# A change to a kernel

A Trainium2 kernel in Tile. Each change is traced through the code before it is run; then its result is given, and at the end why.

## The inputs

From the reference program:

~~~python
D_MODEL = 1024
BATCH = 1
SEQ = 1024
DEPTH = 1
CHUNK = 64
D_MIX = D_MODEL
SSD_WIDTH = D_MIX // 2
ATTN_WIDTH = D_MIX - SSD_WIDTH
SSD_HEAD_DIM = 64
SSD_HEADS = SSD_WIDTH // SSD_HEAD_DIM
SSD_GROUPS = 2
SSD_HPG = SSD_HEADS // SSD_GROUPS
SSD_STATE = 128
SSD_CONV = 4
SSD_CHUNK = CHUNK
XBC_DIM = SSD_WIDTH + 2 * SSD_GROUPS * SSD_STATE
ATTN_HEAD_DIM = 64
ATTN_HEADS = ATTN_WIDTH // ATTN_HEAD_DIM
LEFT_CHUNKS = 8
BAND = (LEFT_CHUNKS + 1) * CHUNK
MAX_REL = 128
N_REL = 2 * MAX_REL + 1
FFN_DIM = 2816
FFN_CONV = 3
ADA_DIM = 6 * D_MODEL
IN_SIZES = (SSD_WIDTH, XBC_DIM, SSD_HEADS, ATTN_WIDTH, ATTN_WIDTH, ATTN_WIDTH)
IN_DIM = sum(IN_SIZES)
IN_SPLITS = [int(v) for v in np.cumsum(IN_SIZES)[:-1]]
EPS = 1e-6
kernel_name = "hymba_ssd_chunkattn_convffn_adaln"
_drawn_inputs = setup_inputs
def setup_inputs(seed: int = 0) -> dict:
    key = jax.random.key(seed)
    ks = jax.random.split(key, 24)
    f32 = jnp.float32
    nrm = lambda k, shape, sc: jax.random.normal(k, shape, f32) * sc
    u = jax.random.uniform(ks[10], (DEPTH, SSD_HEADS), f32)
    dt0 = jnp.exp(u * (jnp.log(0.1) - jnp.log(0.001)) + jnp.log(0.001))
    return {
        "x": nrm(ks[0], (BATCH, SEQ, D_MODEL), 1.0),
        "c": nrm(ks[1], (BATCH, D_MODEL), 1.0),
        "norm_mix_w": 1.0 + nrm(ks[2], (DEPTH, D_MODEL), 0.05),
        "w_ada": nrm(ks[3], (DEPTH, D_MODEL, ADA_DIM), 0.02),
        "b_ada": nrm(ks[4], (DEPTH, ADA_DIM), 0.02),
        "w_in": nrm(ks[5], (DEPTH, D_MODEL, IN_DIM), D_MODEL ** -0.5),
        "ssd_conv_w": nrm(ks[6], (DEPTH, SSD_CONV, XBC_DIM), SSD_CONV ** -0.5),
        "ssd_conv_b": nrm(ks[7], (DEPTH, XBC_DIM), 0.02),
        "dt_bias": dt0 + jnp.log(-jnp.expm1(-dt0)),
        "a_log": jnp.log(jax.random.uniform(ks[8], (DEPTH, SSD_HEADS), f32, 1.0, 16.0)),
        "d_skip": 1.0 + nrm(ks[9], (DEPTH, SSD_HEADS), 0.1),
        "ssd_norm_w": 1.0 + nrm(ks[11], (DEPTH, SSD_WIDTH), 0.05),
        "rel_bias": nrm(ks[12], (DEPTH, ATTN_HEADS, N_REL), 0.5),
        "w_out": nrm(ks[13], (DEPTH, D_MIX, D_MODEL), D_MIX ** -0.5),
        "norm_ffn_w": 1.0 + nrm(ks[14], (DEPTH, D_MODEL), 0.05),
        "w_up": nrm(ks[15], (DEPTH, D_MODEL, 2 * FFN_DIM), D_MODEL ** -0.5),
        "ffn_conv_w": nrm(ks[16], (DEPTH, FFN_CONV, 2 * FFN_DIM), FFN_CONV ** -0.5),
        "w_down": nrm(ks[17], (DEPTH, FFN_DIM, D_MODEL), FFN_DIM ** -0.5),
        "final_norm_w": 1.0 + nrm(ks[18], (D_MODEL,), 0.05),
    }
def setup_inputs(seed=0):
    import zlib
    import numpy as np
    out = dict(_drawn_inputs(seed))
    spreads = {}
    factors = {'norm_mix_w': 3.016,
     'ssd_conv_b': 7.607,
     'd_skip': 27.256,
     'ssd_norm_w': 4.061,
     'rel_bias': 3.727,
     'norm_ffn_w': 2.862}
    for name, (base, spread) in spreads.items():
        noise = np.random.default_rng([zlib.crc32(name.encode()), seed]).standard_normal(out[name].shape)
        drawn = base * np.exp(spread * noise) if base else spread * noise
        out[name] = __import__('jax').numpy.asarray(drawn.astype(out[name].dtype))
    for name, factor in factors.items():
        out[name] = (out[name] * factor).astype(out[name].dtype)
    return out
~~~

## The kernel

This version passes the check below. Parts that the changes do not touch are left out, as marked.

~~~python
from contextlib import ExitStack
import numpy as np
import concourse.bass as bass
import concourse.tile as tile
from concourse import mybir
from concourse.masks import make_identity
from concourse._compat import with_exitstack
F32 = mybir.dt.float32
F32R = mybir.dt.float32r
AF = mybir.ActivationFunctionType
ALU = mybir.AluOpType
PSUM = bass.MemoryType.PSUM
P = 128
D = 1024
# ... lines 15 to 28 left out
XS = (4, 6, 7, 7)
# ... lines 30 to 34 left out
SH_M, SC_M, G_M, SH_F, SC_F, G_F = (8 * i for i in range(6))
# ... lines 36 to 122 left out
def attention_plan(start=85850, slack=60, ahead=(0.72, 1.18)):
# ... lines 124 to 129 left out
    A = {128: 410, 256: 510, 384: 620, 512: 730, 640: 830}
# ... lines 131 to 214 left out
                    pl.add(("H",) + a, "A", H[w], [("T",) + a], pr + .01 * t, "pt", ("W",) + a)
                    pl.add(("L",) + a, "V", L[w], [("H",) + a], pr + .01 * t)
                    deps = [("L",) + a] + ([("W", p, g, h, t - 1)] if t else [])
                    if p >= 2:
                        deps += [("VL", p, 2, k) for k in range(g + 1)]
                    pl.add(("W",) + a, "PE", sum(2 * max(111, (c + 32) / 2.4) for c in cols), deps, pr + .01 * t - .005,
                           "pv" if t == 0 else None, ("Y", p, g, h))
                deps = []
                if g == 0 and p:
                    deps = [("m", p) if p > 1 else ("m", 1)]
                pl.add(("C", p, g, h), "A", 590, [("W",) + a], pr - .1)
                pl.add(("Y", p, g, h), "V", 690, [("C", p, g, h)] + deps, pr - .1)
                for r in range(4):
                    i = 4 * g + r
                    last = max(t for t, bank in enumerate(BANKS[g]) if any(r in key_rows(g, j) for j in bank))
                    pl.add(("PF", p, i, h), "D", 0, [("T", p, g, h, last)])
    for p in (2, 3):
        for hh in range(2):
            pl.add(("VH", p, 2, hh), "A", 600, [("W", p - 2, 1, h, 4) for h in range(2)], 4 * p - 5, at=start + 7000)
            pl.add(("VL", p, 2, hh), "V", 690, [("VH", p, 2, hh)], 4 * p - 5)
    for n in range(7):
        deps = ([], [("m", 0)], [("VL", 2, 2, 0), ("VL", 2, 2, 1)], [("VL", 3, 2, 0), ("VL", 3, 2, 1)])[n] if n < 4 else [
            ("X", 2, 7, 0), ("X", 2, 7, 1)]
        pl.add(("mload", n), "D", 8000 if n < 2 else 7000 if n < 4 else 9000, deps, at=start + 11000)
        pl.add(("m", n), "V", 1220, [("mload", n)], 90)
    return pl
@with_exitstack
def tile_block(ctx: ExitStack, tc: tile.TileContext, x, ccol, pk, w_ada, w_first, w_ft, w_z,
               w_out, w_up, w_down, bias, fnw, xt, out, dbg=None):
    nc = tc.nc
    V, A, T, G = (InOrder(tc, e) for e in (nc.vector, nc.scalar, nc.tensor, nc.gpsimd))
    def dump(name, ap):
        if dbg and name in dbg:
            nc.sync.dma_start(dbg[name], ap)
    def mm3(ps, lh, ll, rh, rl, start, stop, more=False):
        T.matmul(ps, lh, rh, start=start, stop=False, skip_group_check=more)
        T.matmul(ps, lh, rl, start=False, stop=False, skip_group_check=more)
        T.matmul(ps, ll, rh, start=False, stop=stop, skip_group_check=more)
    def split(hi, lo, src, ehi, elo, scale=None, at=None):
        if scale is not None:
            with tc.issue_after(at) if at else ExitStack():
                A.activation(hi, src, AF.Copy, scale=scale)
            V.scalar_tensor_tensor(lo, src, scale, f32(hi), op0=ALU.mult, op1=ALU.subtract)
            return
        i = A.activation(hi, src, AF.Copy) if ehi is A else ehi.tensor_copy(hi, src)
        return i, elo.tensor_tensor(lo, src, f32(hi), ALU.subtract)
    const = ctx.enter_context(tc.tile_pool(name="const", bufs=1))
    rw = ctx.enter_context(tc.tile_pool(name="rw", bufs=1, reuse_waits="tile"))
    es_l = ExitStack()
    wu = es_l.enter_context(tc.tile_pool(name="wu", bufs=2, reuse_waits="tile"))
    dram = ctx.enter_context(tc.tile_pool(name="dram", bufs=1, space=bass.MemoryType.DRAM))
    pkc = const.tile([P, KT + NFFN], F32, name="pkt")
    cc, pkt = pkc[:, 0:KT], pkc[:, KT:]
    pkr = const.tile([P, NPK - NFFN], F32, name="pkr")
    rows_ = rw.tile([P, 2, D], F32, tag="w0", name="rows")
    rowa, rowb = rows_[:, 0, :], rows_[:, 1, :]
    raws = rw.tile([P, 2, D], F32, tag="w1", name="raws")
    ident = const.tile([P, P], F32, name="ident")
    mhalf = const.tile([P, 8], F32, name="mhalf")
    modc = const.tile([P, 48], F32, name="modc")
    st1 = const.tile([P, 64], F32, name="st1")
    stc = [0]
    def stat(n=1):
        if stc[0] + n > 64:
            stc[0] = 0
        a = st1[:, stc[0]:stc[0] + n]
        stc[0] += n
        return a
    powd = []
    def rstd(ms, eps=EPS):
        n = ms.shape[-1]
        r = stat(n)
        G.tensor_scalar(ms, ms, eps, 1.0, op0=ALU.add, op1=ALU.mult)
        powd[:] = [G.tensor_tensor(r, ms, mhalf[:, 0:n], ALU.pow).ins]
        return r
    nc.sync.dma_start(pkc, ccol)
    make_identity(nc, ident)
    G.memset(mhalf, -0.5)
    G.memset(mhalf[:, 7:8], EPS)
    rawc = [0]
# ... lines 295 to 303 stand in the diff
    def cols_to_dram(cols, ps, t, d):
        T.matmul(ps, cols, ident, start=True, stop=True)
        A.activation(t, ps, AF.Copy)
        nc.sync.dma_start(d, t)
    wls = []
    def wu_pair(src, hieng, loeng):
        t = raw_tile()
        nc.sync.dma_start(t, src)
        wh = wu.tile([P, 1024], F32R, tag="wh", name="wh")
        if not wls:
            wls.append(wu.tile([P, 2, 1024], F32R, tag="w2", bufs=1, name="wl"))
        wl = wls[0][:, rawc[0] % 2, :]
        split(wh, wl, t, hieng, loeng)
        return wh, wl
    es_ht = ExitStack()
    htp = es_ht.enter_context(tc.tile_pool(name="htp", bufs=1, side="left", reuse_waits="tile"))
    hth, htl = ([htp.tile([P, 4, KT, P], F32R, tag=f"{n}{i}", name=f"h{n}{i}") for i in range(2)]
                for n in "HL")
    def ht(hh, kt):
        return hth[hh][:, :, kt, :], htl[hh][:, :, kt, :]
    def c4(ap):
        return ap.rearrange("p (a b) -> p a b", a=4)
    pad = ctx.enter_context(tc.tile_pool(name="pad", bufs=1, side="right"))
    pad.tile([P, 8], F32, name="pad")
    es_y = ExitStack()
    yp = es_y.enter_context(tc.tile_pool(name="yp", bufs=1, side="right"))
    es_at = ExitStack()
    qkp = es_at.enter_context(tc.tile_pool(name="qkp", bufs=12, side="right"))
    vp = es_at.enter_context(tc.tile_pool(name="vp", bufs=1, side="right"))
    es_p1 = ExitStack()
    psv = es_p1.enter_context(tc.tile_pool(name="psv", bufs=1, space=PSUM, reuse_waits="tile"))
    es_0 = ExitStack()
    s0 = es_0.enter_context(tc.tile_pool(name="s0", bufs=1, side="right"))
    ps0b = es_0.enter_context(tc.tile_pool(name="ps0b", bufs=1, space=PSUM, side="right"))
    es_0a = ExitStack()
    ps0 = es_0a.enter_context(tc.tile_pool(name="ps0", bufs=1, space=PSUM))
    def qk_tile(dt):
        return qkp.tile([P, 1024], dt, tag="qk", name="qk")
    amix2 = const.tile([P, 16], F32, name="amix")
    amix, am1 = amix2[:, 0:8], amix2[:, 8:16]
    bmix = const.tile([P, 8], F32, name="bmix")
    affn = const.tile([P, 8], F32, name="affn")
    bffn = const.tile([P, 8], F32, name="bffn")
    def mod_scale(dst, sc, nw, kt, n=1):
        t = stat(n)
        V.tensor_tensor(t, modc[:, sc + kt:sc + kt + n], pkt[:, B_ADA + sc + kt:B_ADA + sc + kt + n],
                        ALU.add)
        V.scalar_tensor_tensor(dst[:, kt:kt + n], t, 1.0, pkr[:, nw - NFFN + kt:nw - NFFN + kt + n],
                               op0=ALU.add, op1=ALU.mult)
    def mod_shift(dst, sh, kt, n=1):
        return V.tensor_tensor(dst[:, kt:kt + n], modc[:, sh + kt:sh + kt + n],
                        pkt[:, B_ADA + sh + kt:B_ADA + sh + kt + n], ALU.add)
    na2 = const.tile([P, 16], F32, name="na")
    na, ctmp = na2[:, 0:8], na2[:, 8:16]
    qk = {}
    vv = vp.tile([P, NT, 2, 2, 2, 64], F32R, name="v")
    def new_pair(p):
        names = ("kl", "kh", "q") if p == 1 else ("q", "kh", "kl")
        qk[p] = {n: [qk_tile(F32R) for _ in range(2)] for n in names}
    evs = []
    def ev_tile():
        return evs[-1]()
    def evac_steps(p, which, hh, ps):
        d = qk[p]
        c = slice(hh * 512, hh * 512 + 512)
        up, dn = slice(64, 128), slice(0, 64)
        def move(dst, o, src, r, sc):
            nc.sync.dma_start(f32(dst[o, c]), f32(src[r, sc]))
        if which == 0:
            q0, q1 = d["q"]
            lo = ev_tile()
            qc, lc = q0[:, c], lo
            A.activation(qc, ps, AF.Copy, scale=0.125)
            move(q1, up, q0, up, c)
            yield
            vi = V.scalar_tensor_tensor(lc, ps, 0.125, f32(qc), op0=ALU.mult, op1=ALU.subtract)
            move(q1, dn, lo, up, slice(0, 512))
            move(q0, up, lo, dn, slice(0, 512))
        else:
            (kh0, kh1), (kl0, kl1) = d["kh"], d["kl"]
# ... lines 384 to 403 left out
        st = s_tile()
# ... lines 405 to 410 left out
        return A.activation(dst, xt, AF.Square, scale=1.0 / 32.0, accum_out=ms)
# ... lines 412 to 419 left out
    def rstd_row():
        rrow.append(ps0.tile([P, 512], F32, tag="tp0", bufs=2, name="rrow"))
        for j in range(4):
            T.transpose(rrow[0][:, j * P:(j + 1) * P], xr[4 + j].to_broadcast([P, P]), ident)
# ... lines 424 to 435 left out
    def h_block(hh, kt, tps=None):
# ... lines 437 to 455 left out
    for st in range(NT):
        xts.append(qk_tile(F32))
    new_pair(0)
    def x_load(st):
        return nc.sync.dma_start(xts[st], x[st * P:(st + 1) * P, :])
    def x_square(st, eng):
        ms = stat()
        junk = (s0.tile([P, D], F32, tag="junk", name="junk") if eng is A
                else wu.tile([P, 1024], F32, tag="wh", name="xjunk"))
        if eng is A:
            norm_to(xts[st], junk, ms)
            if st > 3:
                A.activation(ms, ms, AF.Identity, bias=mhalf[:, 7:8])
        else:
            V.tensor_tensor_reduce(out=junk, in0=xts[st], in1=xts[st], scale=1.0 / D, scalar=EPS,
                                   op0=ALU.mult, op1=ALU.add, accum_out=ms)
        return ms
    rlast = []
    def x_rstd(ms):
        r = stat()
        with tc.issue_after(rlast[0]) if rlast else ExitStack():
            rlast[:] = [G.tensor_tensor(r, ms, mhalf[:, 0:1], ALU.pow).ins]
        return r
    def x_scale(st, r, eng, c=slice(0, D)):
# ... lines 480 to 490 left out
    for st in range(4):
        xl3 = x_load(st)
# ... lines 493 to 509 left out
    def row_c(j):
        V.tensor_copy(rowa[:, 512 * j:512 * j + 512], crow[j])
    adw = wu.tile([P, 2, 1024], F32, tag="w2", bufs=1, name="adat2")
    md_t = [wu.tile([P, 1024], F32, tag="wh", name="adat"), adw[:, 0, :]]
    md_p = stat(4)
    for n, t in enumerate(md_t):
        for j in range(2):
            c = slice(512 * j, 512 * j + 512)
            with tc.issue_after(xl3.ins):
                ml = nc.sync.dma_start(t[:, c], w_ada[(SC_M, SH_M)[n]][:, c])
    def mod_dot(k):
        n, j = divmod(k, 2)
        t = md_t[n][:, 512 * j:512 * j + 512]
        V.tensor_tensor_reduce(out=t, in0=t, in1=crow[j], scale=1.0, scalar=0.0,
                               op0=ALU.mult, op1=ALU.add, accum_out=md_p[:, k:k + 1])
        if k == 1:
            for j in range(2):
                V.scalar_tensor_tensor(amix[:, 0:1], md_p[:, j:j + 1], pkt[:, NMIX:NMIX + 1],
                                       amix[:, 0:1] if j else am1[:, 0:1], op0=ALU.mult, op1=ALU.add)
    row_c(0)
    first, rest = slice(0, 256), slice(256, D)
    rs = []
    for st in range(4):
        ms = x_square(st, A)
        if st == 3:
            mod_dot(0)
        V.tensor_scalar(ms, ms, EPS, None, op0=ALU.add)
        rs.append(x_rstd(ms))
        if st == 0:
            row_c(1)
        if st < 2:
            x_scale(st, rs[st], V)
    for st in (2, 3):
        x_scale(st, rs[st], A, first)
    x_scale(2, rs[2], A, rest)
    def first_qk(acc, n, hh, kts, js=slice(0, 4)):
        w = slice(n * P, (n + 1) * P)
        for kt in kts:
            mm3(c4(acc)[:, js], wsh[:, kt, w], ws_lo(kt)[:, w], *(t[:, js] for t in ht(hh, kt)),
                kt == 0 and js.start == 0, kt == KT - 1, hh == 0)
    def first_v(vps, hh, kts, bs=range(4)):
        for b in bs:
            for kt in kts:
                mm3(vps[b], hth[hh][:, b, kt, :], htl[hh][:, b, kt, :], wsh[:, kt, 256:768],
                    ws_lo(kt)[:, 256:768], kt == 0, kt == KT - 1)
    def evac_v(vps, hh, b):
        o = vv[:, 4 * hh + b].rearrange("p q h s d -> p (q h) s d")
        split(o[:, :, 0, :], o[:, :, 1, :], vps[b][:, 0:256].rearrange("p (a d) -> p a d", d=64), A, V)
        V.tensor_copy(xts[2 + hh][:, 256 * b:256 * b + 256], vps[b][:, 256:512])
    def mods_first():
        for k in (1, 2, 3):
            mod_dot(k)
        return V.scalar_tensor_tensor(bmix[:, 0:1], md_p[:, 2:3], pkt[:, B_ADA + SH_M:B_ADA + SH_M + 1],
                                      md_p[:, 3:4], op0=ALU.add, op1=ALU.add), ml.ins
    be = []
    def bias_early():
        for h in range(2):
            t = rowb[:, 512 * h:512 * h + 512]
            with tc.issue_after(xload.ins):
                nc.sync.dma_start(t, bias[h][:, 128:640])
            G.memset(t[0:64, 448:512], -1e30)
            be.append(t)
    xr = {}
    for hh in range(2):
        accs = [ps0.tile([P, 512], F32, tag="acc0", bufs=2, name="acc0") for n in range(2)]
        vps = [psv.tile([P, 512], F32, tag=t, bufs=1, name="vps") for t in ("acc", "pv")]
        vps += [ps0b.tile([P, 512], F32, tag="acc0", bufs=2, name="vps") for n in range(2)]
        split_at = KT - (1, 4)[hh]
        evs.append(lambda: s0.tile([P, D], F32R, tag="junk", name="evl")[:, 0:512])
        tail = range(split_at, KT)
        for kt in range(KT):
            if hh == 0:
                if kt == 0:
                    bm, ml = mods_first()
                else:
                    at = last_lo.ins if kt == 1 else wlo.ins
                    mod_col(SC_M + kt, wu.tile([P, 1024], F32, tag="wh", name="adat"), at, ml)
                    mod_col(SH_M + kt, adw[:, kt % 2, :], last_lo.ins if kt == 2 else at, ml)
                    V.scalar_tensor_tensor(amix[:, kt:kt + 1], modc[:, SC_M + kt:SC_M + kt + 1],
                                           pkt[:, NMIX + kt:NMIX + kt + 1], am1[:, kt:kt + 1],
# ... lines 590 to 595 stand in the diff
                    (A.activation(wsh[:, kt, :], t, AF.Copy) if kt else V.tensor_copy(wsh[:, kt, :], t))
                with tc.issue_after(bm.ins):
                    wlo = V.tensor_tensor(ws_lo(kt), t, f32(wsh[:, kt, :]), ALU.subtract)
# ... lines 599 to 606 stand in the diff
                for k in ((1, 2, 3), (4, 5), (6, 7))[kt]:
                    with tc.issue_after(vlast) if k == 1 else ExitStack():
                        hb = h_block(1, k)
                    if k == 3:
                        wpin = hb
                    mpin = [hb[1].ins]
            if hh == 0 and kt == 0:
                x_scale(3, rs[3], A, rest)
            if hh == 0 and kt < KT - 1:
                tps = h_tp(0, kt + 1)
            if hh == 0 and kt == 0:
                warm_up(WARM[5])
# ... lines 619 to 625 stand in the diff
                    for k in range(4):
                        with tc.issue_after(xload.ins):
                            xload = nc.sync.dma_start(xts[4 + k], xt[k])
                        if k == 1:
                            bias_early()
                    with tc.issue_after(xload.ins):
                        nc.sync.dma_start(pkr, pk)
            if kt < split_at:
                for n in range(2):
                    first_qk(accs[n], n, hh, (kt,))
                first_v(vps, hh, (kt,))
        T.on, T.last = True, None
        if hh == 0:
            steps = h_steps(0)
            V.on = A.on = True
            V.last = A.last = None
            for b in range(4):
                first_v(vps, 0, tail, (b,))
                if b == 2:
                    rstd_row()
                    next(steps)
                evac_v(vps, 0, b)
                if b > 1:
                    next(steps)
            vlast = V.last
            for n in range(2):
                first_qk(accs[n], n, 0, tail)
                evac_qk(0, n, 0, accs[n])
            V.on = A.on = False
        else:
            for n in range(2):
                first_qk(accs[n], n, 1, tail)
                mpin.append(evac_qk(0, n, 1, accs[n]).ins)
            es_0a.close()
            ps1 = es_p1.enter_context(tc.tile_pool(name="ps1", bufs=1, space=PSUM,
                                                   reuse_waits="tile"))
            for b in range(4):
                first_v(vps, 1, tail, (b,))
                if b == 0:
                    s00 = [score_half(0, 0, h) for h in BOTH]
                evac_v(vps, 1, b)
        T.on = False
    es_0.close()
    with tc.issue_after(mpin[-1]):
        V.tensor_scalar(pkr[:, SNW:SCW], pkr[:, SNW:SCW], 512.0 ** 0.5, None, op0=ALU.mult)
    pp = es_at.enter_context(tc.tile_pool(name="pp", bufs=8, side="right", reuse_waits="tile"))
    bp = es_at.enter_context(tc.tile_pool(name="bp", bufs=3, side="right", reuse_waits="tile"))
    ptp = es_at.enter_context(tc.tile_pool(name="ptp", bufs=1, side="right", reuse_waits="tile"))
    evp = es_at.enter_context(tc.tile_pool(name="evp", bufs=1, side="right", reuse_waits="tile"))
    evs.append(lambda: evp.tile([P, 512], F32R, tag="ev", name="ev"))
    pst = es_p1.enter_context(tc.tile_pool(name="pst", bufs=1, space=PSUM, side="right",
                                           reuse_waits="tile"))
    ya = yp.tile([P, NT, 512], F32, tag="y", name="ya")
    for hh in range(2):
        nc.sync.dma_start(ya[:, 4 * hh:4 * hh + 4, 256:512], c4(xts[2 + hh]))
    pt = ptp.tile([P, 6, 512], F32R, name="pt")
    ptc = [0]
    def p_tile():
        return pp.tile([P, 640], F32, tag="p", name="p")
    def tp_tile():
        return pst.tile([P, 512], F32, tag="tp", bufs=2, name="tp")
    class Weighted:
        def __init__(self, p, g, h):
            self.at = p, g, h
            self.left, self.parts, self.pv = sum(map(len, BANKS[g])), {}, None
        def turn(self, t):
            p, g, h = self.at
            tps, used = tp_tile(), 0
            for j in BANKS[g][t]:
                for r in key_rows(g, j):
                    c = (j - max(0, 4 * g + r - 4)) * P
                    T.transpose(tps[:, used:used + P], probs[p, 4 * g + r, h][:, c:c + P], ident)
                    used += P
            k = ptc[0] % 3
            ptc[0] += 1
            self.parts[t] = pt[:, 2 * k, 0:used], pt[:, 2 * k + 1, 0:used], tps[:, 0:used]
        def high(self, t):
            hi, lo, tps = self.parts[t]
            A.activation(hi, tps, AF.Copy)
        def low(self, t):
# ... lines 706 to 736 left out
    def conv_silu(ft, dst):
        if ft == 4:
            ps = rowb
        else:
            if ft == 6:
                ps = early["s"]
            else:
                wh, wl = wu_pair(w_ft[ft], A, V)
                ps = s_tile()
                gemm_ft(wh, wl, [ps[:, 0:512], ps[:, 512:1024]])
        w = [pkr[:, SCW + 4 * ft + j:SCW + 4 * ft + j + 1] for j in range(4)]
        A.activation(dst, ps, AF.Identity, scale=w[3], bias=pkr[:, SCB + ft:SCB + ft + 1])
# ... lines 749 to 765 left out
        off, st, pt_ = 640 - n, st_[p, i, h], probs[p, i, h]
# ... lines 767 to 783 left out
        A.activation(pv_, pv_, AF.Exp, scale=-1.0, bias=nm, accum_out=rs)
# ... lines 785 to 832 left out
        kt, k = divmod(j, 3)
# ... lines 834 to 854 left out
    def do_mload(n):
        if n < 4:
# ... lines 857 to 859 left out
            nc.sync.dma_start(t, w_ada[mod_[n][2]].rearrange("p (a b) -> p a b", a=NT))
        else:
            mod_[n] = qk_tile(F32), rowa, todo.pop(0)
            nc.sync.dma_start(mod_[n][0], w_ada[mod_[n][2]])
# ... lines 864 to 932 left out
    for ft in range(4):
        xt = bcp.tile([P, S], F32, tag="rm", bufs=2, name="xst")
        conv_mods(5 + ft, conv_silu(ft, xt))
        for hh in range(2):
# ... lines 937 to 940 left out
            A.activation(xs[:, 4 * hh:4 * hh + 4, ft * P:(ft + 1) * P],
# ... lines 942 to 997 left out
        for kt in range(KT):
# ... lines 999 to 1112 left out
    for st in range(NT):
# ... lines 1114 to 1119 left out
        if st in (0, 1, 2, 3):
# ... lines 1121 to 1126 left out
        if st in (4, 5):
# ... lines 1128 to 1130 left out
    for st in range(NT):
# ... lines 1132 to 1217 left out
    def wout_rhs(st, part, at=None):
# ... lines 1219 to 1224 left out
    def wout_half(n, ks=slice(0, 8), fill=()):
        st, part = n // 2, n % 2
        if ks.start == 0:
            if part == 0:
                if not xrs:
                    xrs.append(wu.tile([P, 2, 2, 512], F32, tag="w2", bufs=1, name="xr"))
# ... lines 1231 to 1248 left out
    def wout_row(st, first=(), mid=(), end=()):
        xr = xr_.pop(st)
        m = [stat(), stat()]
        for dh in range(2):
# ... lines 1253 to 1258 left out
            V.tensor_tensor(xr[:, dh, :], src, xr[:, dh, :], ALU.add)
            nc.scalar.dma_start(x1d[st * P:(st + 1) * P, halves[dh]], xr[:, dh, :])
            A.activation(x1[dh][:, st, :], xr[:, dh, :], AF.Square, scale=1.0 / 32.0, accum_out=m[dh])
        for fn in mid:
            fn()
        scale_[:] = [(st, xr, rstd2(m))]
# ... lines 1265 to 1269 left out
    def row_scale(at=None):
        for st, xr, r in scale_:
            for dh in range(2):
                with tc.issue_after(at) if at else ExitStack():
                    if st == NT - 1 and dh == 1:
                        V.tensor_scalar(x1[dh][:, st, :], xr[:, dh, :], r, None, op0=ALU.mult)
                    else:
                        A.activation(x1[dh][:, st, :], xr[:, dh, :], AF.Copy, scale=r)
# ... lines 1278 to 1731 left out
        for st in sts:
# ... lines 1733 to 1805 left out
    for st in R4:
# ... lines 1807 to 1809 left out
    for st in R4:
# ... lines 1811 to 1813 left out
    for st in R4:
        V.tensor_tensor(u2[st], p1[st], X[st], sub)
    for st in R4:
# ... lines 1817 to 1820 left out
    for st in R4:
        V.tensor_tensor(u3[st], X[st], u2[st], sub)
    for st in R4:
# ... lines 1824 to 1826 left out
    for st in R4:
# ... lines 1828 to 1831 left out
    for st in R4:
        V.tensor_tensor(u3[st], u3[st], X[st], ALU.add)
    for st in R4:
# ... lines 1835 to 1840 left out
    for st in R4:
        V.tensor_tensor(u2[st], u2[st], Z[st], ALU.add)
    for st in R4:
# ... lines 1844 to 1915 left out
def _layout(i):
# ... lines 1917 to 1930 left out
    ft = [w_in[:, 512 + P * j:512 + P * (j + 1)] for j in range(8)] + [pairs[j] for j in (3, 4, 6, 7, 9, 10)]
    w_ft = np.stack([w.reshape(KT, P, P).transpose(1, 0, 2).reshape(P, KT * P) for w in ft])
# ... lines 1933 to 1938 left out
    arrs = dict(
        x=a["x"][0], ccol=np.concatenate([cols(a["c"][0], KT), pk[:, 0:NFFN]], axis=1), pk=pk[:, NFFN:],
        w_ada=a["w_ada"][0].T.reshape(48, P, D), w_first=w_first, w_ft=w_ft, w_z=w_z,
# ... lines 1942 to 1960 left out
~~~

## The check

Each version is built for the chip and then run in the instruction-level simulator with its race detector on. The run must end, and the outputs must be finite and agree with the reference within bounds. A version can fail by a data race, a semaphore race, a deadlock, NaN or inf, wrong values, a read of memory that it has not written, or a refusal by the build. The simulator fills memory that was never written with NaN and refuses most reads of bytes that still belong to an earlier tile. Tile gives a tile its slot at its first write; tiles of one tag take their slots in the order in which the code first writes them, while other ready work may be reordered; a deadlock over slots is found when the kernel is built.

## Change 1, to the kernel above

~~~diff
--- before.py
+++ after.py
@@ -295,9 +295,10 @@
     def raw_tile(n=1024):
         rawc[0] += 1
         return raws[:, rawc[0] % 2, 0:n]
+    mload = [None]
     def mod_col(ft, t, at=None, q=None):
         with tc.issue_after(q) if q else ExitStack():
-            nc.sync.dma_start(t, w_ada[ft])
+            mload[0] = nc.sync.dma_start(t, w_ada[ft]).ins
         with tc.issue_after(at) if at else ExitStack():
             V.tensor_tensor_reduce(out=t, in0=t, in1=rowa, scale=1.0, scalar=0.0,
                                    op0=ALU.mult, op1=ALU.add, accum_out=modc[:, ft:ft + 1])
@@ -590,6 +591,11 @@
                                            op0=ALU.mult, op1=ALU.add)
                     bm = mod_shift(bmix, SH_M, kt)
                 t = raw_tile(768)
+                if kt > 5:
+                    with tc.issue_after(mload[0]):
+                        ml = x_load(kt - 2).ins
+                    with tc.issue_after(i.ins):
+                        xr[kt - 2] = x_rstd(x_square(kt - 2, A))
                 with tc.issue_after(ml):
                     wload = nc.sync.dma_start(t, w_first[kt])
                 with tc.issue_after(bm.ins) if not kt else ExitStack():
@@ -599,8 +605,9 @@
                 for st in range(4, NT):
                     if XL[st - 4] == kt:
                         V.tensor_copy(xts[st][:, 0:1], amix[:, min(kt, 5):min(kt, 5) + 1])
-                        with tc.issue_after(wload.ins):
-                            xload = x_load(st)
+                        if st > 5:
+                            with tc.issue_after(wload.ins):
+                                xload = x_load(st)
             if hh == 0:
                 i, last_lo = h_block(0, kt, tps=tps if kt else None)
             elif kt < 3:
@@ -619,7 +626,7 @@
                 V.on = A.on = T.on = False
             if hh == 0:
                 for st in range(4, NT):
-                    if XS[st - 4] == kt:
+                    if XS[st - 4] == kt and st > 5:
                         with tc.issue_after((last_lo if st == 7 else i).ins):
                             xr[st] = x_rstd(x_square(st, V if st == 7 else A))
                 if kt == KT - 1:
~~~

### Trace

1. The diff, hunk by hunk.
   - Hunk 1: adds the list `mload = [None]`. `mod_col` stores the instruction of its `w_ada[ft]` load in it, still on `nc.sync`.
   - Hunk 2: for `kt > 5`, inside the `hh == 0` branch before `wload`, adds `x_load(kt - 2)` behind `mload[0]`. It rebinds `ml` to that load and computes `xr[kt - 2]` through `x_square(..., A)` behind `i.ins`. Touched: `xts[4]`, `xts[5]`, tag `junk` of `s0`, and two `stat()` columns per trip.
   - Hunk 3: the `XL` loop keeps its one-column `V.tensor_copy` for every tile and loads only `st > 5`.
   - Hunk 4: the `XS` loop squares only `st > 5`.

2. Are all four tiles still loaded and squared exactly once? At `kt = 6`, `kt - 2 = 4`, and at `kt = 7`, `kt - 2 = 5`. Trips 0 to 5 do neither. Tiles 6 and 7 keep the old route, since `XS = (4, 6, 7, 7)` gives `kt = 7` for both. So `xr` receives keys 4, 5, 6 and 7, which are the keys that `rstd_row` reads as `xr[4 + j]`. `rstd_row` runs after the whole `kt` loop, so every key exists by then.

3. Can the one-column copy into `xts[4]` or `xts[5]` come after the new load and spoil column 0? `XL` is among the lines left out. The passing order bounds it: tile 4 was squared at `kt = 4` and tile 5 at `kt = 6`, each after its load in the `XL` loop, so `XL[0] <= 4` and `XL[1] <= 6`. The new loads are at 6 and 7. For tile 5 with `XL[1] = 6`, the copy is still in trip 6 and the load in trip 7. The copy comes first in code for both tiles, and the DMA overwrites all 1024 columns. That write after write crosses engines, and Tile puts a semaphore there from the tile's access history.

4. Is the slot order of tag `qk` altered? Twelve slots serve eight `xts` tiles and six pair tiles. The first writes of `xts[4..6]` are the one-column copies, which hunk 3 leaves in place at the same trips. The pair tiles are first written by `evac_qk` after the loop. First writes keep their order and the last accesses of the `xts` tiles are unchanged, so the last two pair tiles still wait for the same released tiles.

5. Is anything overwritten before the square reads it? The next writer of `xts[4]` and `xts[5]` is `nc.sync.dma_start(xts[4 + k], xt[k])` at `kt == KT - 1`, later in trip 7 than the new block. The square of tile 5 comes before it in code, so the write after read is tracked, and the DMA must wait for the ScalarE read. Issue order on the DMA queue alone would not settle the two DMA writes of one tile either, since two DMAs through one engine are not ordered, as the Trainium skill states under "Two DMAs through the same engine are not ordered". The tracked write after write supplies a completion wait, and the square in between forces it as well.

6. Names. `mload[0]` is set by the calls to `mod_col` in trips 1 to 7, so it holds the `SH_M + kt` load of the same trip when the block runs at 6 or 7. `i` was bound in trip `kt - 1` by `i, last_lo = h_block(0, kt...)`. `ml` was a raw instruction from `mods_first()` (`ml.ins`), and `x_load(kt - 2).ins` is also one, so `tc.issue_after(ml)` and the `q` argument of `mod_col` in trip 7 receive the same kind. `mods_first` reads the outer `ml` as a handle, but it is called only at `hh == 0, kt == 0`, before any rebinding.

7. Is `xload` still bound where it is read? Its readers are the trip-7 block, `bias_early` and the `pkr` load. Tile 6 is squared at trip 7 after the `XL` loop, so its load occurs at some trip up to 7 and binds `xload` before line `with tc.issue_after(xload.ins)`. That closes it without knowing `XL`.

8. Can the new edges make a cycle? Chain in trip 6: `wload` after `x_load(4)`, after the `SH_M + 6` load, after the previous `ml`. `x_load(4)` also waits for the copy from trip 4 or earlier, which reads an `amix` column written then. In trip 7: the `mod_col` loads follow `x_load(4)`, `x_load(5)` follows the `SH_M + 7` load, and `wload` follows that. `adw[:, kt % 2]` waits for the reduction of trip `kt - 2`, and the `wh` slot for an earlier reduction. Every edge points to an instruction earlier in the code. The `x_load(6)` and `x_load(7)` edges go to a `wload` already issued in their own trip.

9. Slots on the square's side: `junk` has one buffer. Its uses become squares of 4, 5 and 6, then `evl` in `evac_qk`. The order is unchanged, and each square releases its tile without needing a later one. On GpSimd the `pow` chain through `rlast` stays 4, 5, 6, 7, and `pow` 4 needs only the square of 4. If the `G` wrapper keeps order, the operations behind `pow` 4 merely wait longer, because no ancestor of `pow` 4 lies after it.

10. `stat()` columns: up to the loop, `md_p` takes 4 and tiles 0 to 3 take 8, with 8 more for tiles 4 to 7, near 20 of 64 in the visible lines. The number of calls is the same and `xr[4]` gets its columns later, so its life is shorter. No visible wrap reaches it. The unseen body of `h_block` is called with the same trips.

11. Arithmetic: `x_square` on `A` for `st > 3` adds EPS through `mhalf[:, 7:8]`, then `x_rstd` raises to -0.5. Both tiles used `A` before, so the values are the same. All operands are in SBUF with fp32 types, legal for ScalarE and GpSimd. No PSUM tile is touched by the new lines.

12. Weighing. No fault was found. The riskiest new access is `x_load(5)` in trip 7, between the one-column copy and the `xt[1]` load of the same tile. The copy, load, square and reload stand in that order in code, and Tile's tracked dependencies close it. What remains open is hidden use of the name `mload` or of `xload` in the left-out lines. The forecast is a pass, as this is a rescheduling of two loads and two squares.

Verdict before the run: it passes the check (chance of passing: 88 in 100).

### Result

The version passed the check. It also gave the right result on a Trainium2 chip.

## Why change 1 passed

A near version read memory that it had not written, or went out of bounds:

~~~text
RuntimeError: Attempt to read data for sbuf tensor qk_126 (id: 31) accessed memory that's partially uninitialized
~~~

From that version to this one:

~~~diff
--- before.py
+++ after.py
@@ -595,4 +595,6 @@
                     with tc.issue_after(mload[0]):
                         ml = x_load(kt - 2).ins
+                    with tc.issue_after(i.ins):
+                        xr[kt - 2] = x_rstd(x_square(kt - 2, A))
                 with tc.issue_after(ml):
                     wload = nc.sync.dma_start(t, w_first[kt])
@@ -625,5 +627,5 @@
             if hh == 0:
                 for st in range(4, NT):
-                    if XS[st - 4] == kt:
+                    if XS[st - 4] == kt and st > 5:
                         with tc.issue_after((last_lo if st == 7 else i).ins):
                             xr[st] = x_rstd(x_square(st, V if st == 7 else A))
~~~

The place most easily broken is the read of `xts[4]` and `xts[5]` by `x_square`. Their loads now run in trips 6 and 7, while the old loop squared by `XS = (4, 6, 7, 7)`, that is tile 4 in trip 4 and tile 5 in trip 6. Before the load, only column 0 of each tile has been written, by `V.tensor_copy(xts[st][:, 0:1], ...)`.

This version puts `xr[kt - 2] = x_rstd(x_square(kt - 2, A))` directly after `ml = x_load(kt - 2).ins`, and the guard `and st > 5` drops the early squares. Each square is therefore written after its load, and Tile's tracked read-after-write dependency supplies the wait.

The near version moved the loads but had neither of these lines. Its trip-4 square read 1024 columns of a tile of which one was written, and the simulator reported `partially uninitialized` on `qk_126`. That this is `xts[4]` is likely, since the message gives only the tile's name, which all `qk` tiles share, and a number. The rule comes from the code and the message: Tile orders a read only behind writes that stand earlier in the code, so it cannot wait for a load written two trips later.

The trace in hindsight. The forecast was right. Step 2 decided it: all four tiles are loaded and squared once, with tiles 4 and 5 in trips 6 and 7. Steps 5 and 12 add the needed order, "copy, load, square and reload", though the early square as the danger was never spelled out. The bounds of step 3, `XL[0] <= 4` and `XL[1] <= 6`, are inferred from the passing order because `XL` is left out. Step 10 rests on the unseen body of `h_block`. The pass settles the doubt of step 12 about hidden uses of `mload` or `xload`, and the build found no cycle of the kind step 8 looked for.

To carry over. When a load is moved to a later trip of an unrolled Tile loop, check that every read of what it loads moves behind it in code order. An early small write such as a one-column copy gives the tile its slot but does not fill it.
